# A change to a kernel

A Trainium2 kernel in Tile. Each change is traced through the code before it is run; then its result is given, and at the end why.

## The inputs

From the reference program:

~~~python
D_MODEL = 1024
BATCH = 1
SEQ = 1024
DEPTH = 1
N_META = 16
HGRN_HEAD_V = 128
HGRN_WIDTH = D_MODEL // 2
HGRN_HEADS = HGRN_WIDTH // HGRN_HEAD_V
HGRN_EXPAND = 128
HGRN_KDIM = HGRN_HEADS * HGRN_EXPAND
CHUNK = 64
POOL_WINDOWS = (2, 4, 8, 16)
POOL_GROUPS = len(POOL_WINDOWS)
POOL_WIDTH = D_MODEL // 2
POOL_GROUP_DIM = POOL_WIDTH // POOL_GROUPS
D_FF = 2816
CONV_WIDTH = 3
EPS = 1e-6
LOG_FLOOR = 1e-30
SPLITS = (HGRN_KDIM, HGRN_KDIM, HGRN_WIDTH, HGRN_WIDTH, POOL_WIDTH, D_MODEL, D_MODEL)
IN_COLS = sum(SPLITS)
kernel_name = "hybrid_hgrn2_pool_convffn_trunk"
_drawn_inputs = setup_inputs
def setup_inputs(seed: int = 0) -> dict:
    key = jax.random.key(seed)
    ks = jax.random.split(key, 24)
    nrm = lambda k, shape, s: jax.random.normal(k, shape, jnp.float32) * s
    gain = lambda k, shape: 1.0 + nrm(k, shape, 0.05)
    return {
        "x": nrm(ks[0], (BATCH, SEQ, D_MODEL), 1.0),
        "meta_tokens": nrm(ks[1], (N_META, D_MODEL), 1.0),
        "mix_norm_pre": gain(ks[2], (DEPTH, D_MODEL)),
        "mix_norm_post": gain(ks[3], (DEPTH, D_MODEL)),
        "w_in": nrm(ks[4], (DEPTH, D_MODEL, IN_COLS), D_MODEL ** -0.5),
        "hgrn_lower_bounds": nrm(ks[5], (DEPTH, HGRN_KDIM), 0.5),
        "hgrn_out_norm": gain(ks[6], (DEPTH, HGRN_WIDTH)),
        "w_branch_hgrn": nrm(ks[7], (DEPTH, HGRN_WIDTH, D_MODEL), HGRN_WIDTH ** -0.5),
        "pool_proj": nrm(ks[8], (DEPTH, POOL_GROUPS, POOL_GROUP_DIM, POOL_GROUP_DIM), POOL_GROUP_DIM ** -0.5),
        "pool_scale": gain(ks[9], (DEPTH, POOL_WIDTH)),
        "w_branch_pool": nrm(ks[10], (DEPTH, POOL_WIDTH, D_MODEL), POOL_WIDTH ** -0.5),
        "w_out": nrm(ks[11], (DEPTH, D_MODEL, D_MODEL), D_MODEL ** -0.5),
        "ffn_norm_pre": gain(ks[12], (DEPTH, D_MODEL)),
        "ffn_norm_post": gain(ks[13], (DEPTH, D_MODEL)),
        "ffn_w_gate": nrm(ks[14], (DEPTH, D_MODEL, D_FF), D_MODEL ** -0.5),
        "ffn_w_up": nrm(ks[15], (DEPTH, D_MODEL, D_FF), D_MODEL ** -0.5),
        "ffn_conv_w": nrm(ks[16], (DEPTH, CONV_WIDTH, D_FF), CONV_WIDTH ** -0.5),
        "ffn_conv_b": nrm(ks[17], (DEPTH, D_FF), 0.02),
        "ffn_w_down": nrm(ks[18], (DEPTH, D_FF, D_MODEL), D_FF ** -0.5),
    }
def setup_inputs(seed=0):
    import zlib
    import numpy as np
    out = dict(_drawn_inputs(seed))
    spreads = {}
    factors = {'ffn_conv_b': 4.908}
    for name, (base, spread) in spreads.items():
        noise = np.random.default_rng([zlib.crc32(name.encode()), seed]).standard_normal(out[name].shape)
        drawn = base * np.exp(spread * noise) if base else spread * noise
        out[name] = __import__('jax').numpy.asarray(drawn.astype(out[name].dtype))
    for name, factor in factors.items():
        out[name] = (out[name] * factor).astype(out[name].dtype)
    return out
~~~

## The kernel

This version passes the check below. Parts that the changes do not touch are left out, as marked.

~~~python
from contextlib import ExitStack
import concourse.bass as bass
import concourse.tile as tile
from concourse import mybir
from concourse.masks import make_identity
from concourse._compat import with_exitstack
F32 = mybir.dt.float32
F32R = mybir.dt.float32r
U8 = mybir.dt.uint8
AF = mybir.ActivationFunctionType
ALU = mybir.AluOpType
P = 128
D = 1024
SEQ = 1024
NM = 16
L = SEQ + NM
KD = D // P
HALO = 2
T0 = NM - HALO
TQ = L - T0
CW = TQ // 3
HEADS = 4
B = 32
# ... lines 24 to 32 left out
HT = 514
EARLY = 4
EARLY_F = 6
KEPT = 9
EARLY_G = 2
SUMS_AT = {5: (2,), 6: (2, 1), 8: (3,), 9: (1, 3), 10: (1, 4), 11: (4, 0), 12: (0, 0)}
FM_SLOTS = 24
# ... lines 40 to 51 stand in the diff
ROWS = [[(HALO, P), (HALO + P, P), (0, HALO)]]
ROWS += [[(HALO + (3 * c + i - 1) * P, P) for i in range(3)] for c in (1, 2)]
CH_Q = [(0, CW), (CW, CW), (2 * CW, CW)]
@with_exitstack
def trunk_kernel(ctx: ExitStack, tc: tile.TileContext, x, meta_tokens, mix_norm_pre,
                 mix_norm_post, w_in, hgrn_lower_bounds, hgrn_out_norm, w_branch_hgrn,
# ... lines 58 to 62 left out
    const = ctx.enter_context(tc.tile_pool(name="const", bufs=1))
    upool = ctx.enter_context(tc.tile_pool(name="upool", bufs=2))
    wst = ctx.enter_context(tc.tile_pool(name="wst", bufs=3))
    sm = ctx.enter_context(tc.tile_pool(name="sm", bufs=4))
    PSUM = bass.MemoryType.PSUM
    stage = {}
    def open_pool(key, bufs, space=bass.MemoryType.SB):
        stage[key] = ExitStack()
        cnt[0] += 1
        stage[key, "p"] = stage[key].enter_context(
            tc.tile_pool(name=f"{key}{cnt[0]}", bufs=bufs, space=space, reuse_waits="tile"))
    def close_pool(*keys):
        for key in keys:
            stage[key].close()
    dram = ctx.enter_context(tc.tile_pool(name="dram", bufs=1, space=bass.MemoryType.DRAM))
    def nm(s):
# ... lines 79 to 85 stand in the diff
        return stage["ps", "p"].tile([P, 512], F32, tag="ps", name=nm(name))
    def pair(name):
        return stage["pf", "p"].tile([P, 1024], F32, tag="pf", name=nm(name))
    def pair_banks(name="pt"):
        t = pair(name)
        return t[:, :512], t[:, 512:]
    def wraw_tile():
        return wst.tile([P, 1024], F32, tag="wraw", name=nm("wraw"), bufs=NRAW)
    def small(shape, name, tag, bufs=4):
        return sm.tile(shape, F32, tag=tag, name=nm(name), bufs=bufs)
    def rr(a):
        return a.bitcast(F32)
    open_pool("fm", FM_SLOTS)
    open_pool("ps", 8, PSUM)
    eps_t = const.tile([P, 1], F32, name="eps_t")
    dve.memset(eps_t, EPS)
    act.activation(small([P, 1], "std", "ns"), eps_t, AF.Sqrt)
    ident = const.tile([P, P], F32, name="ident")
    make_identity(nc, ident)
    onesm = const.tile([P, P], F32, name="onesm")
# ... lines 106 to 110 left out
    def wsplit(src, n_k, n_c, eng=dve, raw=None):
        if raw is None:
            raw = wst.tile([P, n_k * n_c], F32, tag="wraw", name=nm("wraw"), bufs=NRAW, padded_shape=[P, 1024])
        if src is not None:
            nc.sync.dma_start(raw.rearrange("p (k c) -> p k c", k=n_k), src)
        hi = wst.tile([P, n_k * n_c], F32R, tag="whi", name=nm("whi"), padded_shape=[P, 1024])
        lo = wst.tile([P, n_k * n_c], F32R, tag="wlo", name=nm("wlo"), padded_shape=[P, 1024])
        act.copy(hi, raw)
        eng.tensor_tensor(lo, raw, rr(hi), ALU.subtract)
        return (hi.rearrange("p (k c) -> p k c", k=n_k), lo.rearrange("p (k c) -> p k c", k=n_k))
    class Loader:
        def __init__(self, srcs, get=wsplit):
            self.srcs, self.get, self.got, self.at = srcs, get, [], 0
            self.ahead()
        def ahead(self):
            while len(self.got) < min(len(self.srcs), self.at + AHEAD):
                self.got.append(self.get(*self.srcs[len(self.got)]))
# ... lines 128 to 130 left out
    def wblock(w, k0, n_k, c0, n_c):
        return w[k0 * P : (k0 + n_k) * P, c0 : c0 + n_c].rearrange("(k p) c -> p k c", p=P)
    def mm3(ps, a, b, first, last):
        (ahi, alo), (bhi, blo) = a, b
        pe.matmul(ps, ahi, bhi, start=first, stop=False)
        pe.matmul(ps, ahi, blo, start=False, stop=False)
        pe.matmul(ps, alo, bhi, start=False, stop=last)
    def proj(w, col, n_k, xs, chunks, ws=None, name="pj"):
        if ws is None:
            ws = wsplit(wblock(w, 0, n_k, col, P), n_k, P)
        whi, wlo = ws
        banks = [bank(name) for _ in chunks]
        for k in range(n_k):
            for (lo, n), ps in zip(chunks, banks):
# ... lines 145 to 147 left out
            for (lo, n), ps in zip(chunks, banks):
                xhi, _ = xs(k, lo, n)
                pe.matmul(ps[:, :n], wlo[:, k, :], xhi, start=False, stop=(k == n_k - 1))
        return banks
    class Strassen:
        ORDER = ("P1", "P2", "P6", "P5", "P3", "P7", "P4")
        SECOND = ("P5", "P3", "P7")
        MOVING = dict(P1="b11", P2="b21", P3="b22", P4="t4", P5="t1", P6="t2", P7="t3")
        n_kept = 0
        def __init__(self, units, run, early, quarters, span, put, whole, keep=None):
            self.units, self.run, self.early, self.bq = units, run, early, quarters
            self.span, self.put, self.whole, self.keep = span, put, whole, keep
            self.raws, self.sums, self.p1s, self.halves = {}, {}, {}, {}
# ... lines 161 to 163 left out
            for u in run:
                self.seq += [(u, p) for p in self.ORDER if u >= early or p not in ("P1", "P2")]
            self.got, self.at, self.prompt = [], 0, []
        def ahead(self, n):
            while len(self.got) < min(len(self.seq), self.at + n):
                i = len(self.got)
                if i < 2 * self.n_kept:
# ... lines 171 to 174 left out
                    continue
                if i % 2 == 0:
                    self.hi = wst.tile([P, 1024], F32R, tag="whi", name=nm("whi"))
                    self.lo = wst.tile([P, 1024], F32R, tag="wlo", name=nm("wlo"))
# ... lines 179 to 181 left out
                act.copy(hi, src)
                (pool_e if 4 <= i < 2 * self.early else dve).tensor_tensor(lo, src, rr(hi), ALU.subtract)
                self.got.append((hi, lo))
        def load_first(self, u):
            w, c = self.units[u]
            t = wraw_tile()
            nc.sync.dma_start(t.rearrange("p (k c) -> p k c", k=KD), wblock(w, 0, KD, c, P))
            v = t.rearrange("p (k c) -> p k c", k=KD)
            self.raws[u, "first"] = (v[:, :4], v[:, 4:])
        def load_unit(self, u):
# ... lines 192 to 195 left out
            for h in range(2):
                t = wraw_tile()
                v = t.rearrange("p (k c) -> p k c", k=4)
                self.loaded = nc.sync.dma_start(v, wblock(w, 4 * h, 4, c, 2 * P))
# ... lines 200 to 202 left out
            sa, sb = slot(1024, name="swa"), slot(1024, name="swb")
            s1, s2, s3, s4 = (t[:, i * 512 : (i + 1) * 512].rearrange("p (k c) -> p k c", k=4)
                              for t in (sa, sb) for i in range(2))
# ... lines 206 to 209 left out
            self.sums[u] = (s1, s2, s3, s4)
        def operand(self, u, p):
            if (u, "first") in self.raws and p in ("P1", "P2"):
                return self.raws[u, "first"][p == "P2"]
            if p in ("P1", "P2", "P4"):
                return self.raws[u, "raw"][("P1", "P2", "P4").index(p)]
            return self.sums[u][("P5", "P6", "P7", "P3").index(p)]
        def product(self, u, p, then=None):
            assert self.seq[self.at] == (u, p)
# ... lines 219 to 229 stand in the diff
                    pe.matmul(x[:, o : o + w], whi[:, k, :], xh[:, c : c + w], start=(k == 0), stop=False)
                    pe.matmul(x[:, o : o + w], whi[:, k, :], xl[:, c : c + w], start=False, stop=False)
                for c, o, w in cuts:
                    pe.matmul(x[:, o : o + w], wlo[:, k, :], xh[:, c : c + w], start=False, stop=(k == 3))
            x = x[:, o0 : o0 + n]
            if then and self.prompt:
                then(x)
                self.ahead(self.prompt.pop(0) - self.at)
# ... lines 238 to 242 left out
        def half(self, key, i, n, name):
            if key not in self.halves:
                self.halves[key] = slot(2 * HT, name=name)
            return self.halves[key][:, i * HT : i * HT + n]
# ... lines 247 to 252 left out
        def first(self, u):
# ... lines 254 to 256 left out
            return (lambda: self.product(u, "P1", lambda x: act.copy(self.p1s[u], x)),
# ... lines 258 to 263 left out
        def rest(self, u):
            p1 = u2 = self.p1s[u]
            own = slice(self.span(u)[2] - HT + HALO, self.span(u)[2])
# ... lines 267 to 276 left out
        def finish(self):
            for i, u in enumerate(self.run):
# ... lines 279 to 284 left out
    def halves_tmp(n):
        t = slot(8 * n, name=nm("tt"))
        return [t[:, i * 4 * n : (i + 1) * 4 * n].rearrange("p (k t) -> p k t", k=4) for i in range(2)]
    def parts(q, d, bq):
        n = 4 // len(bq[q])
        return [(slice(i * n, (i + 1) * n), t[:, :, d]) for i, t in enumerate(bq[q])]
    def put(q, src, d, eng, bq=None):
# ... lines 292 to 305 stand in the diff
        put("t4", t4, d, dve, bq)
        yield
    def row_rstd(ssq, rows, tag):
        std = small([P, 1], "std", tag + "s")
        act.activation(std[:rows], ssq[:rows], AF.Sqrt, bias=eps_t[:rows], scale=1.0 / D)
        rstd = small([P, 1], "rstd", tag + "r")
        dve.reciprocal(rstd[:rows], std[:rows])
        return rstd
    def norm_steps(row, rows, gbc):
        ssq = small([P, 1], "ssq", "nq")
# ... lines 316 to 319 left out
        for j in range(2):
            n = slice(j * 512, (j + 1) * 512)
# ... lines 322 to 325 left out
    def feature_steps(un, rows, uhi, ulo, t_at, more=None):
        for j in range(2):
# ... lines 328 to 333 left out
            act.copy(h, src)
# ... lines 335 to 339 left out
    def to_features(*args):
        for _ in feature_steps(*args):
            pass
    uhi_f, ulo_f = ubig(F32R, "uhi"), ubig(F32R, "ulo")
    uhi = uhi_f.rearrange("p (k t) -> p k t", k=KD)
    ulo = ulo_f.rearrange("p (k t) -> p k t", k=KD)
    WIN = w_in[0]
    CQ, CF, CI, CG, CV, CA, CB = 0, 512, 1024, 1536, 2048, 2560, 3584
    row_tiles = [(0, NM)] + [(NM + P * i, P) for i in range(NCH)]
    def load_row(t0, rows):
        row = slot(D, name="row")
        src = meta_tokens[:, :] if t0 == 0 else x[0, t0 - NM : t0 - NM + rows, :]
        nc.sync.dma_start(row[:rows], src)
        return row
    def load_wi(j):
        raw = slot(1024, name="wiraw")
        nc.sync.dma_start(raw.rearrange("p (k c) -> p k c", k=2), wblock(WIN, 2 * j, 2, CI, 512))
# ... lines 357 to 365 left out
    NPR = 4 * KF + 3 * HEADS
    for at, n, src in ((0, 3 * KF, ffn_conv_w[0].rearrange("j (f p) -> (j f) p", p=P)),
                       (3 * KF, KF, ffn_conv_b[0].rearrange("(f p) -> f p", p=P)),
                       (4 * KF, HEADS, hgrn_lower_bounds[0].rearrange("(h p) -> h p", p=P)),
                       (4 * KF + HEADS, HEADS, hgrn_out_norm[0].rearrange("(h p) -> h p", p=P)),
                       (4 * KF + 2 * HEADS, HEADS, pool_scale[0].rearrange("(h p) -> h p", p=P))):
        nc.sync.dma_start(prow[at : at + n], src)
    par = const.tile([P, NPR], F32, name="par")
    cvw = par[:, : 3 * KF].rearrange("p (j f) -> p j f", j=3)
    cvb = par[:, 3 * KF : 4 * KF]
    lbt, ong, psc = (par[:, 4 * KF + i * HEADS : 4 * KF + (i + 1) * HEADS] for i in range(3))
    lb = const.tile([P, HEADS], F32, name="lb")
    oml = const.tile([P, HEADS], F32, name="oml")
    def params():
# ... lines 380 to 382 left out
        gam = const.tile([P, HEADS], F32, name="gam")
        gsum = const.tile([P, HEADS], F32, name="gsum")
# ... lines 385 to 392 left out
    def warm(n):
        for _ in range(n):
            pe.matmul(junk_bank[:, :P], onesm, ident, start=True, stop=True)
    wi = []
    def split_wi(raw):
        if len(wi) < 3:
            hi, lo = (wst.tile([P, 1024], F32R, tag=t, name=nm(t)) for t in ("whi", "wlo"))
        else:
            hi, lo = slot(1024, F32R, "wihi"), slot(1024, F32R, "wilo")
        act.copy(hi, raw)
# ... lines 403 to 405 left out
    def meta_features():
        um.append(slot(KD * 2 * B, F32R, "um").rearrange("p (k t) -> p k t", k=KD))
        act.copy(um[0][:, :, :B], rr(uhi[:, :, :B]))
        dve.tensor_copy(um[0][:, :, B:], rr(ulo[:, :, :B]))
    def v_mm(ps, t0, k):
        hi, lo = wi[k // 2]
        c = slice((k % 2) * 512, (k % 2) * 512 + 512)
        if t0:
            mm3(ps[:, :], (uhi[:, k, t0 : t0 + P], ulo[:, k, t0 : t0 + P]), (hi[:, c], lo[:, c]), k == 0, k == KD - 1)
        else:
            if k < KD - 1:
                pe.matmul(ps[: 2 * B], um[0][:, k], hi[:, c], start=(k == 0), stop=False)
            pe.matmul(ps[:NM], uhi[:, k, :NM], lo[:, c], start=False, stop=False)
            if k == KD - 1:
# ... lines 420 to 427 stand in the diff
            nc.sync.dma_start(vd[(t0 - NM) // P], v)
    uns = {}
    def v_norm(i):
        if i < len(vtiles):
            uns[i] = norm_rows(rows_in[i], vtiles[i][1], g1)
    t12 = {}
    def sums_of(t0):
        a = slice(t0 - 512, t0 - 512 + P)
        t1, t2 = t12[a.start] = halves_tmp(P)
        def more(j, src):
# ... lines 438 to 440 left out
            else:
                dve.tensor_tensor(t2, src, t1, ALU.subtract)
        return more
    def v_feat(i):
        if i < len(vtiles):
# ... lines 446 to 452 stand in the diff
    mtmps = slot(P + len(LEVELS) * P // 2, name="mtmps")
    mtmp = mtmps[:, :P]
    def own_blocks(dst, src, n):
        for i in range(P // B):
            r = slice(i * B, (i + 1) * B)
# ... lines 458 to 463 left out
    own_blocks(mbase, mtmp, B)
    for i, h in enumerate(LEVELS):
# ... lines 466 to 471 left out
        masks[h] = const.tile([P, B // 2], U8, name=f"mask{h}")
        own_blocks(masks[h], mt, B // 2)
    again = const.tile([P, L], U8, name="again")
    pool_e.memset(again, 1)
    pool_e.memset(again[:, 0:1], 0)
    pool_e.memset(again[:, NM:].rearrange("p (c t) -> p c t", c=NCH)[:, :, 0:1], 0)
    def V(c, h):
        return heads[h]["v"][:, c * P : (c + 1) * P]
    def u_all(k, lo, n):
        return uhi[:, k, lo : lo + n], ulo[:, k, lo : lo + n]
    def u_q(k, lo, n):
        return uhi[:, k, T0 + lo : T0 + lo + n], ulo[:, k, T0 + lo : T0 + lo + n]
    def blocks(t, lo, h):
        return t[:, lo:L].rearrange("p (b two h) -> p b two h", two=2, h=h)
    heads = [dict() for _ in range(HEADS)]
    sgs = {}
    def post_f(h, pf):
        kk, b, f, f2 = slot(L, name="kk"), slot(L, name="b"), slot(L, name="f"), slot(L, name="f2")
        for (lo, n), ps in zip(CH_ALL, pf):
# ... lines 491 to 502 left out
    def post_q(h, pq):
        q = slot(L, name="q")
        for (lo, n), ps in zip(CH_ALL, pq):
            act.activation(q[:, lo : lo + n], ps[:, :n], AF.Copy, scale=oml[:, h : h + 1])
        heads[h]["q"] = q
    def head_steps(h):
        q, kk, b, lf = (heads[h][z] for z in ("q", "kk", "b", "f"))
# ... lines 510 to 515 stand in the diff
        near = small([P, NCH * B], "near", "near", 2)
        pool_e.memset(near, 0.0)
        pool_e.memset(scm, 0.0)
        def level_in(lv):
            lo = 0 if 2 * lv <= NM else NM
            nb = (L - lo) // (2 * lv)
            d = slot(L, name="d")
# ... lines 523 to 531 left out
        def level_mm(lv, qk):
            ps = bank("sl")
            half = lv >= B
            for c in range(NCH):
                t = NM + c * P
                if half:
# ... lines 538 to 541 left out
                    continue
                for i in range(P // B):
                    own = qk[:, t + i * B : t + (i + 1) * B]
                    rhs = own.rearrange("p (b two h) -> p b two h", two=2, h=lv)[:, :, 1, :]
                    pe.matmul(ps[i * B : (i + 1) * B, c * B // 2 : (c + 1) * B // 2], own, rhs, start=True, stop=True)
            pm = None
            if 2 * lv <= NM:
                pm = bank("sm")
                rhs = qk[:, :NM].rearrange("p (b two h) -> p b two h", two=2, h=lv)[:, :, 1, :]
                pe.matmul(pm[:NM, : NM // 2], qk[:, :NM], rhs, start=True, stop=True)
            return ps, pm
        def level_out(lv, ps, pm):
            if lv >= B:
                o3 = sc.rearrange("p (c t) -> p c t", c=NCH)
                p3 = ps[:, : NCH * lv].rearrange("p (c h) -> p c h", c=NCH)
                for i in range(P // (2 * lv)):
                    n = 2 * lv * i
                    act.copy(o3[n : n + lv, :, n + lv : n + 2 * lv], p3[n : n + lv])
                return
            n = B // 2
# ... lines 562 to 564 left out
            if pm is not None:
                dve.copy_predicated(scm.rearrange("p (b two h) -> p b two h", two=2, h=lv)[:, :, 1, :],
                                    masks[lv][:NM, : NM // 2].rearrange("p (b h) -> p b h", h=lv),
                                    pm[:NM, : NM // 2].rearrange("p (b h) -> p b h", h=lv))
        pend = []
        for pair in ((2, 4), (8, 16), (32, 64)):
# ... lines 571 to 573 left out
            for o_ in outs:
                level_out(*o_)
        qs, kd = slot(L, name="qs"), slot(L, name="kd")
        act.activation(qs, b, AF.Exp)
        for t0, n, w in ((0, 1, NM), (NM, NCH, P)):
# ... lines 579 to 582 left out
        ebl = small([P, NCH], "ebl", "ebl", 2)
        act.activation(ebl.rearrange("p (c t) -> p c t", t=1),
                       b[:, NM:L].rearrange("p (c t) -> p c t", t=P)[:, :, P - 1 : P], AF.Exp)
        dve.tensor_tensor(kd, kd, kk, ALU.mult)
        dve.tensor_tensor(qs, qs, q, ALU.mult)
        e1 = slot(L, name="e1")
        lo2 = lf.rearrange("p (b two) -> p b two", two=2)[:, :, 1]
        act.activation(e1[:, : L // 2], lo2, AF.Exp)
        act.activation(e1[:, L // 2 :], lo2, AF.Exp, scale=-1.0)
        q2 = q.rearrange("p (b two) -> p b two", two=2)[:, :, 1]
        k2 = kk.rearrange("p (b two) -> p b two", two=2)[:, :, 1]
        dve.tensor_tensor(q2, q2, e1[:, : L // 2], ALU.mult)
        dve.tensor_tensor(k2, k2, e1[:, L // 2 :], ALU.mult)
        yield
        kt = slot(NCH * P, name="kt")
        for j in range(2):
            pt = bank("pt")
            for i in range(4):
                t = NM + (4 * j + i) * P
                pe.transpose(pt[:, i * P : (i + 1) * P], kd[:, t : t + P], ident)
# ... lines 603 to 609 stand in the diff
            for i in range(P // B):
                own = slice(NM + c * P + i * B, NM + c * P + (i + 1) * B)
                pe.matmul(ps[i * B : (i + 1) * B, c * B : (c + 1) * B], kk[:, own], q[:, own], start=True, stop=True)
        near3 = near.rearrange("p (c t) -> p c t", c=NCH)
        dve.copy_predicated(near3, mbase.rearrange("p (o t) -> p o t", o=1).to_broadcast([P, NCH, B]),
                            ps[:, : NCH * B].rearrange("p (c t) -> p c t", c=NCH))
        for i in range(P // B):
            r = slice(i * B, (i + 1) * B)
            act.copy(sc.rearrange("p (c i t) -> p c i t", c=NCH, i=P // B)[r, :, i, :], near3[r])
        pm = bank("sm")
        pe.matmul(pm[:NM, :NM], kk[:, :NM], q[:, :NM], start=True, stop=True)
        dve.copy_predicated(scm, mbase[:NM, :NM], pm[:NM, :NM])
# ... lines 622 to 628 stand in the diff
            cs = [c for c in range(4 * j, 4 * j + 4) if c < NCH - 1]
            for c in cs:
                i = c - 4 * j
                pe.matmul(ps[:, i * P : (i + 1) * P], kt[:, c * P : (c + 1) * P], V(c, h), start=True, stop=True)
            for c in cs:
                i = c - 4 * j
                dve.scalar_tensor_tensor(st[:, (c + 1) * P : (c + 2) * P], st[:, c * P : (c + 1) * P],
# ... lines 636 to 646 stand in the diff
            for i in range(4):
                c = 4 * j + i
                t = NM + c * P
                pe.matmul(ps[:, i * P : (i + 1) * P], V(c, h), sc[:, c * P : (c + 1) * P], start=True, stop=False)
                pe.matmul(ps[:, i * P : (i + 1) * P], st[:, c * P : (c + 1) * P], qs[:, t : t + P],
                          start=False, stop=True)
            act.copy(o[:, HALO + j * 512 : HALO + (j + 1) * 512], ps)
        act.activation(rs, o, AF.Square)
        yield
        for lo, n in CH_Q:
# ... lines 657 to 660 left out
        dve.scalar_tensor_tensor(o, o, ong[:, h : h + 1], rs, ALU.mult, ALU.mult)
        sg = sgs[h]
        dve.tensor_tensor(o, o, sg, ALU.mult)
        heads[h] = dict(o=o)
    sgd = dram.tile([EARLY_G, P, TQ], F32, name="gscr")
    def post_g(h, pg):
# ... lines 667 to 683 stand in the diff
    def pool_split(g):
        w = POOL_WINDOWS[g]
        cur, vp = pooled[g]
        if w > T0 + 1:
            c1 = small([P, 1], "c1", "c1", 2)
            dve.tensor_reduce(c1, vp[:, 0 : T0 + 1], mybir.AxisListType.X, ALU.add)
            dve.tensor_scalar(cur[:, T0 : T0 + 1], c1, float(w) / (T0 + 1), None, ALU.mult)
        dve.scalar_tensor_tensor(cur[:, T0:L], cur[:, T0:L], 1.0 / w, vp[:, T0:L], ALU.mult, ALU.subtract)
        pin[g] = split(cur[:, T0:L], "pl")
    def split(src, name):
        hi, lo_ = slot(TQ, F32R, name + "h"), slot(TQ, F32R, name + "l")
        act.copy(hi, src)
        dve.tensor_tensor(lo_, src, rr(hi), ALU.subtract)
        return hi, lo_
    def post_pp(g, pp):
        a, b_ = slot(TQ, F32R, "phi"), slot(TQ, F32R, "plo")
        for (lo, n), ps in zip(CH_Q, pp):
            act.activation(a[:, lo : lo + n], ps[:, :n], AF.Copy, scale=psc[:, g : g + 1])
            dve.scalar_tensor_tensor(b_[:, lo : lo + n], ps[:, :n], psc[:, g : g + 1], rr(a[:, lo : lo + n]),
# ... lines 703 to 714 stand in the diff
        else:
            nc.sync.dma_start(sd[2 * u + i, :, HT:], g)
    def load_gate(d, b, m):
        d[m] = slot(TQ, name="sa")
        nc.sync.dma_start(d[m], sd[b * KD + m])
    def post_branch(d, m, qa):
        for (lo, n), ps in zip(CH_Q, qa):
# ... lines 722 to 726 left out
        return phi[k][:, lo : lo + n], plo[k][:, lo : lo + n]
    jobs = []
    def job(kind, i):
        if kind == "F":
            return (wblock(WIN, 0, KD, CF + i * P, P), KD, u_all, CH_ALL, lambda r: post_f(i, r))
        if kind == "Q":
# ... lines 733 to 740 stand in the diff
                    lambda r: post_pp(i, r))
        if kind == "BA":
            return (wblock(w_branch_hgrn[0], 0, HEADS, i * P, P), HEADS, a_x, CH_Q, lambda r: post_branch(sas, i, r))
# ... lines 744 to 750 stand in the diff
        steps[0] += 1
        for n, o_ in enumerate(staged):
            at = 3 + n * STAGE_IN[0] // STAGE_IN[1]
            if steps[0] == at + 1:
                for d, t in zip(job_d[o_], wsplit(None, KD, P, raw=raws_j.pop(o_))):
                    nc.sync.dma_start(d, rr(t.rearrange("p k c -> p (k c)")))
        for n, o_ in enumerate(staged):
            if steps[0] == 3 + n * STAGE_IN[0] // STAGE_IN[1]:
                raws_j[o_] = slot(1024, name="jraw")
                nc.sync.dma_start(raws_j[o_].rearrange("p (k c) -> p k c", k=KD), job(*o_)[0])
    def job_weights(src, n_k, n_c, o_):
        if o_ not in job_d:
            return wsplit(src, n_k, n_c)
        both = []
        for tag, d in zip(("whi", "wlo"), job_d[o_]):
            t = wst.tile([P, 1024], F32R, tag=tag, name=nm(tag))
# ... lines 767 to 779 stand in the diff
            [rr(u[:, 4 * i : 4 * i + 4, c]) for u in (uhi, ulo)] for i, c in ((0, a), (1, a), (0, b), (1, b)))
        if a.start in t12:
            t1, t2 = t12[a.start]
        else:
            t1, t2 = halves_tmp(d.stop - d.start)
            dve.tensor_tensor(t2, b12l, b11l, ALU.subtract)
            dve.tensor_tensor(t1, b12h, b11h, ALU.subtract)
            dve.tensor_tensor(t1, t1, t2, ALU.add)
            dve.tensor_tensor(t2, b22h, t1, ALU.subtract)
            dve.tensor_tensor(t2, t2, b22l, ALU.add)
            yield
        put("t1", t1, d, dve, gq)
        put("t2", t2, d, dve, gq)
        dve.tensor_tensor(t1, t2, b11h, ALU.subtract)
        dve.tensor_tensor(t1, t1, b11l, ALU.subtract)
        dve.tensor_tensor(t2, b21h, t2, ALU.subtract)
        dve.tensor_tensor(t2, t2, b21l, ALU.add)
        yield
        put("t3", t1, d, dve, gq)
# ... lines 799 to 806 stand in the diff
        warm(WARM)
        n0, n1 = (norm_steps(rows_in[i], P, g1) for i in range(2))
        next(n0)
        un0 = next(n0)
        f0 = feature_steps(un0, P, uhi, ulo, vtiles[0][0])
# ... lines 812 to 844 left out
        for i in range(2, len(vtiles)):
            ps = bank("pv")
            for k in range(KD):
# ... lines 848 to 853 left out
            if i == 4:
                meta_features()
            v_norm(i + 4)
            if i == 3:
                params()
# ... lines 859 to 865 stand in the diff
                next(sums[j], None)
            v_out(ps, vtiles[i][0])
        gates.load_first(0)
        gates.load_first(1)
        gates.ahead(2)
        for h in range(EARLY_G):
            src, n_k, xs, chunks, post = job("G", h)
            r = proj(None, 0, n_k, xs, chunks, ws=gl.next(), name="pg")
            for j in SUMS_AT.get(9 + 2 * h, ()):
                next(sums[j], None)
            post(r)
            if h == 0:
                gates.load_first(2)
                gates.ahead(4)
            for j in SUMS_AT.get(10 + 2 * h, ()):
                next(sums[j], None)
        close_pool("ps")
        open_pool("pf", 4, PSUM)
        gates.load_first(3)
        for e in range(0, EARLY, 2):
            p = gates.start_pair(e)
            for f in [f[i] for i in range(2) for f in p]:
                f()
                for j in SUMS_AT.get(13, ()) if e == 0 else ():
                    next(sums[j], None)
    gates.finish()
    close_pool("pf")
    open_pool("ps", 8, PSUM)
    loader = Loader([job(*o_)[:2] + (P, o_) for o_ in order if o_[0].isupper()], job_weights)
    def split_z(c, k):
        t = slot(2 * 3 * P, F32R, "zc")
        zs = []
        for t0, n, o in [(HALO, 2 * P, 0), (0, B, 4 * P)] if c == 0 else [(ROWS[c][0][0], 3 * P, 0)]:
            zc = t[:, o : o + 2 * n].rearrange("p (h t) -> p h t", h=2)
            act.copy(zc[:, 0], z[k][:, t0 : t0 + n])
# ... lines 901 to 903 left out
    kept_d = [[dram.tile([P, 1024], F32, name=f"kept{p}{h}") for h in "hl"] for p in range(KEPT)]
    WG, WU = ffn_w_gate[0], ffn_w_up[0]
    stock = []
    def region(i):
        if not stock:
            stock.append(ubig(F32, "stock"))
        return stock[0][:, i * L : i * L + 1024]
    def keep_load(p, i):
        if p < 6:
            e, k = p // 2 * 2, p % 2 * 4
            srcs = [wblock(WG, k, 4, 2 * P * (e + j), P) for j in range(2)]
        else:
            srcs = [wblock(WG, 4, 4, P, P), wblock(WU, 0, 4, 0, P)]
        for j, src in enumerate(srcs):
            nc.sync.dma_start(region(i)[:, j * 512 : j * 512 + 512].rearrange("p (k c) -> p k c", k=4), src)
    def keep_split(p, i):
        hi, lo = region(2 + p % 2).bitcast(F32R), region(4 + p % 2).bitcast(F32R)
        act.copy(hi, region(i))
        dve.tensor_tensor(lo, region(i), rr(hi), ALU.subtract)
        for d, t in zip(kept_d[p], (hi, lo)):
# ... lines 924 to 933 left out
    def keep_unit():
        for h in range(2):
            nc.sync.dma_start(region(6 + h).rearrange("p (k c) -> p k c", k=4), wblock(WG, 4 * h, 4, 0, 2 * P))
    keeps = [lambda: (keep_load(0, 0), keep_load(1, 1))]
    for p_ in range(6):
        keeps.append(lambda p=p_: (keep_split(p, p % 2), keep_load(p + 2, p % 2) if p < 4 else None))
# ... lines 940 to 949 stand in the diff
        if kind == "sa":
            ahl[i] = split(heads[i]["o"], "a")
            continue
        if kind == "c":
            after["F", i]()
            continue
        if kind == "h":
            if i not in gens:
                gens[i] = head_steps(i)
            next(gens[i], None)
            continue
# ... lines 961 to 975 stand in the diff
    if TRUNC:
        close_pool("ps", "fm")
        return
    hs = dram.tile([TQ, D], F32, name="hscr")
    close_pool("ps")
    open_pool("pf", 4, PSUM)
    Q = 4 * HT
    v1, v2 = ubig(F32R, "v1", 4 * Q), ubig(F32R, "v2", 4 * Q)
    fq = {}
    for t, names in ((v1, ("b11h", "b11l", "b21h", "b21l")), (v2, ("b22h", "b22l", "t1h", "t1l"))):
        for i, n in enumerate(names):
            fq[n] = [t[:, i * Q : (i + 1) * Q].rearrange("p (k t) -> p k t", k=4)]
    def add_quarters(*names):
        for q in names:
            for h in "hl":
                fq[q + h] = [slot(2 * HT, F32R, q + h).rearrange("p (k t) -> p k t", k=2) for _ in range(2)]
    g2 = gain_bc(mix_norm_post, "g2")
    g3 = gain_bc(ffn_norm_pre, "g3")
    wlos = [dram.tile([P, D], F32, name=f"wlos{k}") for k in range(KD)]
    def wo_parts(c, k):
        if c == 0:
            hi, lo = wsplit(wblock(w_out[0], k, 1, 0, D), 1, D, pool_e)
# ... lines 998 to 1001 left out
        hi, lo = (wst.tile([P, D], F32R, tag=t, name=nm(t)) for t in ("whi", "wlo"))
        nc.sync.dma_start(rr(lo), wlos[k])
        act.copy(hi, raw)
        return [t.rearrange("p (k c) -> p k c", k=1) for t in (hi, lo)]
    turns = [list(range(KD)), [5, 6, 7, 4, 3, 2, 1, 0], [2, 1, 0, 3, 4, 5, 6, 7]]
    steps = [(c, k) for c in range(3) for k in turns[c]]
    def wo_step(c, k):
        i = steps.index((c, k))
        if c > 0 and i % KD < 3:
# ... lines 1011 to 1015 left out
    def load_res(t0, n):
        row = slot(D, name="row2")
        nc.sync.dma_start(row[:n], x[0, t0 - HALO : t0 - HALO + n, :] if t0 else meta_tokens[T0:NM, :])
        return row
    def t_tmp(n, name):
        return slot(n, name=nm(name))
    def to_quarters(un, t_at, n, banks):
# ... lines 1023 to 1026 left out
        b12, b22 = (b_[:, : 4 * n].rearrange("p (k t) -> p k t", k=4) for b_ in banks)
        if t_at < HT:
            for src, q in ((b12, "b11"), (b22, "b21")):
                put(q, src, slice(t_at, t_at + n), dve)
            return
        d = slice(t_at - HT + HALO, t_at - HT + HALO + n)
        t1, t2 = halves_tmp(n)
        c12, c22 = halves_tmp(n)
        act.copy(c12, b12)
        act.copy(c22, b22)
        def rest():
            combine(dve, t1, c12, ALU.subtract, "b11", d)
            dve.tensor_tensor(t2, c22, t1, ALU.subtract)
            put("t2", t2, d, dve)
            dve.tensor_tensor(c12, c22, c12, ALU.subtract)
            put("t1", t1, d, dve)
            put("b22", c22, d, dve)
            put("t3", c12, d, dve)
            negdiff(t2, t2, "b21", d)
            return lambda: put("t4", t2, d, dve)
        return rest
    def combine(eng, dst, src, op, q, d):
        for h in "hl":
# ... lines 1050 to 1056 left out
    def next_z(n):
        for i in range(len(z_at), min(len(z_at) + n, 3 * KD)):
            z_at[i] = split_z(*steps[i])
    def mix_tile(s_, w, x_, i):
        (whi, wlo), zs = w, z_at[s_]
        k = s_ % KD
        t0, m = ROWS[s_ // KD][i]
        zc = zs[m < P]
        t0 -= ROWS[s_ // KD][0][0] * (m == P)
        for j in range(2):
            n = slice(j * 512, (j + 1) * 512)
            if m == P:
                t = slice(t0, t0 + P)
                mm3(x_[:, n], (zc[:, 0, t], zc[:, 1, t]), (whi[:, 0, n], wlo[:, 0, n]), k == 0, k == KD - 1)
            else:
                both, hi = zc.rearrange("p h t -> p (h t)"), zc[:, 0]
                if k < KD - 1:
                    pe.matmul(x_[: 2 * B, n], both, whi[:, 0, n], start=(k == 0), stop=False)
                pe.matmul(x_[:B, n], hi, wlo[:, 0, n], start=False, stop=False)
                if k == KD - 1:
                    pe.matmul(x_[: 2 * B, n], both, whi[:, 0, n], start=False, stop=True)
    class Rows:
# ... lines 1079 to 1081 left out
        def take(self, i):
            m1, ssq, n = slot(D, name="m1"), small([P, 1], "ssq2", "mq", 6), self.at[i][1]
            x_ = self.x[i]
            if n < P:
                both = slot(D, name="both")
                act.copy(both[:n], x_[B : B + n])
# ... lines 1088 to 1094 left out
        def add(self, i):
            m1, (t0, n) = self.m[i], self.at[i]
            rstd = row_rstd(self.ssq[i], n, "m")
            dve.scalar_tensor_tensor(m1[:n], m1[:n], rstd[:n], rows.pop(t0)[:n], ALU.mult, ALU.add)
            nc.sync.dma_start(hs[t0 : t0 + n, :], m1[:n])
        def norm(self, i):
            m1, ssq, un, n = self.m[i], small([P, 1], "ssq", "nq"), slot(D, name="un"), self.at[i][1]
# ... lines 1102 to 1113 left out
    ysum = [dram.tile([P, 7, 512], F32, name=f"ysum{k}") for k in range(KH)]
    wsum = [dram.tile([P, 4, 512], F32, name=f"wsum{k}") for k in range(KH)]
# ... lines 1116 to 1127 left out
    def sum_w(k):
# ... lines 1129 to 1132 left out
        for n, (d, src) in enumerate(((0, up_[:, 1]), (1, dn[:, 1]), (3, wsum[k][:, 0]), (2, wsum[k][:, 3]))):
# ... lines 1134 to 1143 left out
    def span(up):
        return (2, 0, HT - 2) if up else (0, 254, HT)
    gs, ya_ = {}, {}
    def gate_tile(m):
        if m not in gs:
            gs[m] = slot(2 * HT, name="g")
        return gs[m]
    def conv(m):
        a, g = slot(SEQ, name="y"), gs[m]
        ya_[m] = a.rearrange("p (h t) -> p h t", h=2)
        dve.tensor_scalar(a, g[:, 2 : 2 + SEQ], cvw[:, 2, m : m + 1], cvb[:, m : m + 1], ALU.mult, ALU.add)
        for j in (1, 0):
            dve.scalar_tensor_tensor(a, g[:, j : j + SEQ], cvw[:, j, m : m + 1], a, ALU.mult, ALU.add)
        act.activation(a, a, AF.Gelu_apprx_tanh)
    def put_ffn(u, i, h, a, b, c=None):
        j, up = UNITS[u]
        m = 2 * j + i
        d = ffn.half(("u", u), 1, HT - HALO, "w") if up else gate_tile(m)[:, HT * h : HT + (SEQ - HT + HALO) * h]
# ... lines 1162 to 1183 left out
    ffn = Strassen([((ffn_w_up if up else ffn_w_gate)[0], 2 * j * P) for j, up in UNITS], RUN, EARLY_F, fq,
                   lambda u: span(UNITS[u][1]), put_ffn, whole_ffn,
                   lambda u: gate_tile(2 * UNITS[u][0])[:, HT:])
    kept_tags = iter(["wraw", "wraw", "wraw", "wlo"] + ["whi", "wlo"] * KEPT)
    def kept_tiles(p):
        both = []
        for d in kept_d[p]:
            tag = next(kept_tags)
            t = wst.tile([P, 1024], F32 if tag == "wraw" else F32R, tag=tag, name=nm("kept"), **({"bufs": NRAW} if tag == "wraw" else {}))
# ... lines 1193 to 1201 left out
    def load_ops(s_, k):
# ... lines 1203 to 1205 left out
        lft, rgt = slice(0, 512), slice(512, 1024)
        if s_ == 3:
            t = loads[s_, k] = wst.tile([P, 1024], F32, tag="wlo", name=nm("yw"))
# ... lines 1209 to 1214 left out
            y, w = wst.tile([P, 1024], F32, tag="whi", name=nm("yt")), wraw_tile()
# ... lines 1216 to 1242 left out
            tiles_ = [pair("pm") for _ in range(3)]
# ... lines 1244 to 1340 left out
        held[k] = (hi[:, :512], lo[:, :512]), (hi[:, 512:], lo[:, 512:])
    items = [(s_, k) for s_ in range(3) for k in range(KH)]
    held = {}
# ... lines 1344 to 1420 left out
        for i, (n, ps) in enumerate(parts_of(banks[t])):
# ... lines 1422 to 1447 left out
    for i, (shape, dtype) in enumerate(_OUTS):
# ... lines 1449 to 1455 left out
~~~

## The check

Each version is built for the chip and then run in the instruction-level simulator with its race detector on. The run must end, and the outputs must be finite and agree with the reference within bounds. A version can fail by a data race, a semaphore race, a deadlock, NaN or inf, wrong values, a read of memory that it has not written, or a refusal by the build. The simulator fills memory that was never written with NaN and refuses most reads of bytes that still belong to an earlier tile. Tile gives a tile its slot at its first write; tiles of one tag take their slots in the order in which the code first writes them, while other ready work may be reordered; a deadlock over slots is found when the kernel is built.

## Change 1, to the kernel above

~~~diff
--- before.py
+++ after.py
@@ -40,12 +40,14 @@
 NRAW = 3
 ZA = 4
 AHEAD = 3
-ORDER = ("F0 c0 Q0 h0 F1 h0 c1 Q1 h0 h1 F2 h1 c2 h0 Q2 h1 h2 G2 h0 h1 h2 h0 F3 h0 h2 c3 PV0 h1 h2 h1 Q3 h3 h1 "
-         "h3 h1 PV1 h3 sp0 PV2 h2 h3 sa1 sp1 sp2 PP0 h2 PV3 h2 h3 sp3 PP1 h0 G3 h3 PP2 h3 PP3 BB0 h2 BB1 BB2 "
-         "sa2 BB3 h3 BB4 BB5 sa0 sa3 BA0 BA1 BB6 BA2 BB7 BA3 BA4 BA5 BA6 BA7")
-KEEP_AT = "BB0 BB1 BB2 BB3 BB4 BB5 BA0 BA1 BB6 BA2 BB7"
-STAGE_IN = (11, 10)
-NOT_STAGED = (("F", 0), ("Q", 0), ("G", 3))
+ORDER = ("F0 c0 Q0 h0 F1 c1 h0 v0 Q1 h1 h0 v1 sp0 sp1 F2 h1 PP0 Q2 c2 h1 h0 v2 h2 PP1 h1 sp2 F3 h0 h1 v3 "
+         "h0 h2 h0 PP2 h1 h2 c3 sp3 Q3 h3 h1 h3 h2 PP3 h2 h3 h2 h1 BB0 sa1 BB1 h3 BB2 h3 h3 BB3 h2 BB4 "
+         "BB5 h3 h0 BB6 sa0 BB7 h3 h2 sa2 sa3 BA0 BA1 BA2 BA3 BA4 BA5 BA6 BA7")
+KEEP_LAST = 11
+SPILL = 8
+GATE_RUN = range(KD + 3)
+STAGE_IN = (2, 1)
+NOT_STAGED = (("F", 0), ("Q", 0))
 WARM = 10
 TRUNC = False
 CH_ALL = [(0, 348), (348, 346), (694, 346)]
@@ -79,7 +81,7 @@
         cnt[0] += 1
         return f"{s}_{cnt[0]}"
     def slot(n, dtype=F32, name="s"):
-        return stage["fm", "p"].tile([P, n], dtype, tag="fm", name=nm(name), padded_shape=[P, L])
+        return stage["fm", "p"].tile([P, n], dtype, tag="fm", name=nm(name), padded_shape=[P, NM + SEQ + NM])
     def ubig(dtype, name, n=KD * L):
         return upool.tile([P, n], dtype, tag="u", name=nm(name), padded_shape=[P, KD * L])
     def bank(name="ps"):
@@ -219,11 +221,11 @@
             x = pair(p)
             self.at += 1
             whi, wlo = self.got[self.at - 1]
-            q = self.MOVING[p]
+            q, bq = self.MOVING[p], self.bq(u) if callable(self.bq) else self.bq
             c0, o0, n = self.span(u) if p not in self.SECOND else (HALO, 0, HT - HALO)
             cuts = [(c0, o0, 512 - o0), (c0 + 512 - o0, 512, n - 512 + o0)][: 1 + (n + o0 > 512)]
             for k in range(4):
-                xh, xl = (self.bq[q + h][k * len(self.bq[q + h]) // 4] for h in "hl")
+                xh, xl = (bq[q + h][k * len(bq[q + h]) // 4] for h in "hl")
                 kk = k % xh.shape[1]
                 xh, xl = xh[:, kk, :], xl[:, kk, :]
                 for c, o, w in cuts:
@@ -292,14 +294,14 @@
         for (ks, hi), (_, lo) in zip(parts(q + "h", d, bq or fq), parts(q + "l", d, bq or fq)):
             act.copy(hi, src[:, ks])
             eng.tensor_tensor(lo, src[:, ks], rr(hi), ALU.subtract)
-    def halo(bq):
-        d = slice(0, HALO)
+    def halo(bq, n=HALO):
+        d = slice(0, n)
         b11h, b11l, b21h, b21l = (rr(bq[q + h][0][:, :, d]) for q in ("b11", "b21") for h in "hl")
         for h, src in (("h", b11h), ("l", b11l)):
             for ks, t in parts("t2" + h, d, bq):
                 dve.tensor_copy(t, src[:, ks])
         yield
-        t4 = small([P, 4 * HALO], "halo", "halo", 2).rearrange("p (k t) -> p k t", k=4)
+        t4 = slot(4 * n, name="halo").rearrange("p (k t) -> p k t", k=4)
         dve.tensor_tensor(t4, b21h, b11h, ALU.subtract)
         dve.tensor_tensor(t4, t4, b11l, ALU.subtract)
         dve.tensor_tensor(t4, t4, b21l, ALU.add)
@@ -420,8 +422,10 @@
                 pe.matmul(ps[: 2 * B], um[0][:, k], hi[:, c], start=False, stop=True)
     def v_out(ps, t0):
         if t0 == 0:
-            act.copy(vmeta[:NM], ps[B : B + NM])
-            dve.tensor_tensor(vmeta[:NM], vmeta[:NM], ps[:NM], ALU.add)
+            v = slot(512, name="v")
+            act.copy(v[:NM], ps[B : B + NM])
+            dve.tensor_tensor(v[:NM], v[:NM], ps[:NM], ALU.add)
+            nc.sync.dma_start(vmd, v[:NM])
         else:
             v = slot(512, name="v")
             act.copy(v, ps)
@@ -446,7 +450,7 @@
             t0, rows = vtiles[i]
             to_features(uns[i], rows, uhi, ulo, t0, sums_of(t0) if t0 >= NM + 5 * P else None)
     vd = dram.tile([NCH, P, 512], F32, name="vscr")
-    vmeta = const.tile([P, 512], F32, name="vmeta")
+    vmd = dram.tile([NM, 512], F32, name="vmscr")
     LEVELS = (2, 4, 8, 16)
     masks = {}
     mbase = const.tile([P, B], U8, name="mbase")
@@ -510,6 +514,8 @@
         heads[h]["v"] = slot(NCH * P, name="vh")
         nc.sync.dma_start(heads[h]["v"].rearrange("p (c v) -> p c v", c=NCH),
                           vd[:, :, h * P : (h + 1) * P].rearrange("c p v -> p c v"))
+        vmeta = small([NM, P], "vm", "vm", 2)
+        nc.sync.dma_start(vmeta, vmd[:, h * P : (h + 1) * P])
         sc = slot(NCH * P, name="sc")
         scm = small([NM, NM], "scm", "scm", 2)
         pool_e.memset(sc, 0.0)
@@ -603,7 +609,7 @@
             act.copy(kt[:, j * 512 : (j + 1) * 512], pt)
         pm = bank("pt")
         pe.transpose(pm[:NM, :P], kd[:, :NM], ident)
-        ktm = small([NM, P], "ktm", "ktm", 2)
+        ktm = small([NM, P], "ktm", "ktm", 1)
         act.copy(ktm, pm[:NM, :P])
         ps = bank("sb")
         for c in range(NCH):
@@ -622,7 +628,7 @@
         yield
         st = slot(NCH * P, name="st")
         ps = bank("ds")
-        pe.matmul(ps[:, :P], ktm, vmeta[:NM, h * P : (h + 1) * P], start=True, stop=True)
+        pe.matmul(ps[:, :P], ktm, vmeta, start=True, stop=True)
         act.copy(st[:, :P], ps[:, :P])
         for j in range(2):
             ps = bank("ds")
@@ -636,11 +642,10 @@
                                          ebl[:, c : c + 1], ps[:, i * P : (i + 1) * P], ALU.mult, ALU.add)
         yield
         o, rs = slot(TQ, name="o"), slot(TQ, name="rs")
-        if h < EARLY_G:
-            sgs[h] = slot(TQ, name="sg")
-            nc.sync.dma_start(sgs[h], sgd[h])
+        sgs[h] = slot(TQ, name="sg")
+        nc.sync.dma_start(sgs[h], sgd[h] if h < EARLY_G else sd[2 * KD + h - EARLY_G])
         pm = bank("po")
-        pe.matmul(pm[:, :NM], vmeta[:NM, h * P : (h + 1) * P], scm, start=True, stop=True)
+        pe.matmul(pm[:, :NM], vmeta, scm, start=True, stop=True)
         act.copy(o[:, :HALO], pm[:, T0:NM])
         for j in range(2):
             ps = bank("po")
@@ -667,17 +672,13 @@
         sg = slot(TQ, name="sg")
         for (lo, n), ps in zip(CH_Q, pg):
             act.activation(sg[:, lo : lo + n], ps[:, :n], AF.Sigmoid)
-        if h < EARLY_G:
-            nc.sync.dma_start(sgd[h], sg)
-        else:
-            sgs[h] = sg
+        nc.sync.dma_start(sgd[h], sg)
     pooled, pin = {}, {}
     phi, plo = [None] * HEADS, [None] * HEADS
-    def post_pv(g, pv):
+    def pool_load(g):
         w = POOL_WINDOWS[g]
         vp, cur = slot(L, name="vp"), slot(L, name="cur")
-        for (lo, n), ps in zip(CH_ALL, pv):
-            act.copy(vp[:, lo : lo + n], ps[:, :n])
+        nc.sync.dma_start(vp, pvd[g])
         dve.tensor_tensor_scan(cur[:, :w], vp[:, :w], vp[:, :w], 0.0, ALU.add, ALU.bypass)
         dve.tensor_tensor_scan(cur[:, w:], vp[:, w:], vp[:, : L - w], cur[:, w - 1 : w], ALU.add, ALU.subtract)
         pooled[g] = (cur, vp)
@@ -703,12 +704,17 @@
                                      ALU.mult, ALU.subtract)
         phi[g], plo[g] = a, b_
     sas, sbs, z = {}, {}, {}
-    sd = dram.tile([2 * KD, P, TQ], F32, name="sscr")
+    pvd = dram.tile([HEADS, P, L], F32, name="pvscr")
+    sbd = dram.tile([KD, P, TQ], F32, name="sbscr")
+    sd = dram.tile([2 * KD + HEADS - EARLY_G, P, TQ], F32, name="sscr")
     def put_gate(u, i, h, a, b, c=None):
-        g = slot(HT - HALO * h, name="sg")
+        g = slot(a.shape[-1], name="sg")
         dve.tensor_tensor(g, a, b, ALU.add)
         if c is not None:
             dve.tensor_tensor(g, g, c, ALU.add)
+        if u > KD:
+            nc.sync.dma_start(pvd[2 * (u - KD - 1) + i, :, 512 * h + NM * h : NM + 512 + 512 * h], g)
+            return
         act.activation(g, g, AF.Sigmoid)
         if h == 0:
             nc.sync.dma_start(sd[2 * u + i, :, :HT], g)
@@ -733,8 +739,6 @@
             return (wblock(WIN, 0, KD, CQ + i * P, P), KD, u_all, CH_ALL, lambda r: post_q(i, r))
         if kind == "G":
             return (wblock(WIN, 0, KD, CG + i * P, P), KD, u_q, CH_Q, lambda r: post_g(i, r))
-        if kind == "PV":
-            return (wblock(WIN, 0, KD, CV + i * P, P), KD, u_all, CH_ALL, lambda r: post_pv(i, r))
         if kind == "PP":
             return (pool_proj[0, i].rearrange("(k c) d -> c k d", k=1), 1,
                     lambda k, lo, n: (pin[i][0][:, lo : lo + n], pin[i][1][:, lo : lo + n]), CH_Q,
@@ -744,7 +748,7 @@
         return (wblock(w_branch_pool[0], 0, HEADS, i * P, P), HEADS, p_x, CH_Q, lambda r: post_branch(sbs, i, r))
     order = ORDER.split()
     order = [(o_[:-1], int(o_[-1])) for o_ in order]
-    staged = [o_ for o_ in order if o_ not in NOT_STAGED and (o_[0] in ("F", "Q", "PV") or o_[0] == "G" and o_[1] >= EARLY_G)]
+    staged = [o_ for o_ in order if o_ not in NOT_STAGED and (o_[0] in ("F", "Q"))]
     job_d = {o_: [dram.tile([P, 1024], F32, name=f"{o_[0]}{o_[1]}{h}") for h in "hl"] for o_ in staged}
     steps, raws_j = [0], {}
     def stage_job():
@@ -767,13 +771,16 @@
             nc.sync.dma_start(rr(t), d)
             both.append(t.rearrange("p (k c) -> p k c", k=n_k))
         return both
-    gq = {}
+    gq, vq = {}, {}
     for q, i, t0 in (("b11", 0, T0), ("b21", 1, T0), ("b22", 1, T0 + 512)):
         for h, u in (("h", uhi), ("l", ulo)):
             gq[q + h] = [u[:, 4 * i : 4 * i + 4, t0 : t0 + HT]]
+            vq[q + h] = gq[q + h] if q == "b22" else [u[:, 4 * i : 4 * i + 4, : NM + 512]]
     def two_halves(q):
+        e = T0 if q in ("t2", "t4") else 0
         for h in "hl":
-            gq[q + h] = [slot(2 * HT, F32R, q + h).rearrange("p (k t) -> p k t", k=2) for _ in range(2)]
+            vq[q + h] = [slot(2 * (e + HT), F32R, q + h).rearrange("p (k t) -> p k t", k=2) for _ in range(2)]
+            gq[q + h] = [t[:, :, e:] for t in vq[q + h]]
     def gate_steps(d):
         a, b = (slice(T0 + d.start + o, T0 + d.stop + o) for o in (0, 512))
         (b11h, b11l), (b21h, b21l), (b12h, b12l), (b22h, b22l) = (
@@ -799,8 +806,10 @@
         put("t4", t2, d, dve, gq)
         yield
     ds = [slice(HALO + i * P, HALO + (i + 1) * P) for i in range(4)]
-    gates = Strassen([(WIN, c + 2 * P * j) for c in (CA, CB) for j in range(KD // 2)], range(KD), EARLY, gq,
-                     lambda u: (0, 254, HT), put_gate, lambda u, i: stage_job())
+    gates = Strassen([(WIN, c + 2 * P * j) for c in (CA, CB) for j in range(KD // 2)] + [(WIN, CG + EARLY_G * P)]
+                     + [(WIN, CV + 2 * P * j) for j in range(2)],
+                     GATE_RUN, EARLY, lambda u: vq if u > KD else gq,
+                     lambda u: (0, 248, NM + 512) if u > KD else (0, 254, HT), put_gate, lambda u, i: stage_job())
     vb = [bank("pv") for _ in range(2)]
     E = mybir.EngineType
     with tc.manual_schedule(engines={E.Activation, E.DVE, E.PE}):
@@ -859,7 +868,7 @@
             if i == 5:
                 for q in ("t2", "t1", "t3", "t4"):
                     two_halves(q)
-                sums = [halo(gq)] + [gate_steps(d) for d in ds]
+                sums = [halo(vq, NM)] + [gate_steps(d) for d in ds]
             if i == len(vtiles) - 1:
                 gl = Loader([job("G", h)[:2] + (P,) for h in range(EARLY_G)])
             for j in SUMS_AT.get(i, ()):
@@ -940,10 +949,15 @@
     if KEPT > 6:
         keeps[5] = lambda f=keeps[5]: (f(), keep_unit())
         keeps += [keep_sums, lambda: keep_split(6, 0), lambda: (keep_split(7, 1), keep_load(8, 0)), lambda: keep_split(8, 0)]
-    keep_at = KEEP_AT.split()
+    keep_at = [f"{o_[0]}{o_[1]}" for o_ in order if o_[0].isupper()]
+    keep_at = keep_at[1 + max(keep_at.index(o_) for o_ in keep_at if o_[0] in "FQG"):][-KEEP_LAST:]
+    keep_n = {o_: (n + 1) * len(keeps) // len(keep_at) - n * len(keeps) // len(keep_at) for n, o_ in enumerate(keep_at)}
     z0 = []
     gens, after = {}, {}
     for kind, i in order:
+        if kind == "v":
+            pool_load(i)
+            continue
         if kind == "sp":
             pool_split(i)
             continue
@@ -961,15 +975,19 @@
         src, n_k, xs, chunks, post = job(kind, i)
         if kind in ("BA", "BB"):
             load_gate(sas if kind == "BA" else sbs, kind == "BB", i)
+            if kind == "BA" and i < SPILL:
+                sbs[i] = slot(TQ, name="sb")
+                nc.sync.dma_start(sbs[i], sbd[i])
         ws = loader.next()
         if (kind, i) == ("BA", KD - 1):
             z0 = [split_z(0, k) for k in range(ZA)]
         banks = proj(None, 0, n_k, xs, chunks, ws=ws, name="p" + kind.lower())
         loader.ahead()
         after[kind, i] = post(banks)
-        while keeps and keep_at and keep_at[0] == f"{kind}{i}":
-            keep_at.pop(0)
+        for _ in range(keep_n.get(f"{kind}{i}", 0)):
             keeps.pop(0)()
+        if kind == "BB" and i < SPILL:
+            nc.sync.dma_start(sbd[i], sbs.pop(i))
         if kind == "BA":
             dve.tensor_tensor(sas[i], sas[i], sbs[i], ALU.add)
             z[i] = sas[i]
~~~

### Trace

1. The diff, hunk by hunk.
   - Constants: new `ORDER`, `KEEP_LAST`, `SPILL`, `GATE_RUN = range(11)`, `STAGE_IN`, `NOT_STAGED`.
   - `slot`: pad 1040 to 1056 columns (tag `fm`, 24 slots).
   - `product`: `bq` may be chosen per unit.
   - `halo`: width `n`, `t4` moved from `sm` to `fm`.
   - `v_out`, `vmd`, `head_steps`: meta V goes through DRAM into tag `vm` (2 bufs); `ktm` goes from 2 bufs to 1; `sgs` is always loaded.
   - `post_g`, `pool_load`, `put_gate`, `pvd`, `sbd`, `sd`: results through DRAM; `PV` jobs removed; fewer staged jobs.
   - `vq`, `two_halves`, `gates`: three more units.
   - Keep schedule, `v` steps, the spill and reload of `sbs`.

2. Space. `fm` grows 24 * 16 * 4 = 1536 bytes per partition. `vm` adds 2 * 512 = 1024. Removed are `vmeta` at 2048, one `ktm` at 512 and two `halo` buffers of 32 bytes. The net is 1536 + 1024 - 2048 - 512 - 64 = -64, so the build needs no more than before.

3. Operand columns for units 9 and 10. `vq` b11 and b21 are `u[..., : 528]`, times 0 to 527. For t2 and t4, e = T0 = 14, so a slot holds 2 * (14 + 514) = 1056 columns, exactly the new pad. `gq` is the view `[:, :, 14:]`. `gate_steps` writes gq columns 2 + 128i, which are vq columns 16 + 128i; `halo(vq, NM)` writes columns 0 to 15. Together 0 to 527 are written, and gq columns 0 and 1 are vq columns 14 and 15. For t1 and t3 columns 0 and 1 stay unwritten, but `SECOND` starts at c0 = HALO.

4. Does a matmul cross a bank with span (0, 248, 528)? The cuts are (0, 248, 264) and (264, 512, 264): PSUM columns 248..511 and 512..775, one bank each. For `SECOND` the slice keeps one cut, (2, 0, 512). b22 begins at time 526, so column 2 is time 528 = NM + 512. Old units keep 254 and 514. `own` is `slice(16, 528)`, 512 wide.

5. Destinations. Unit 8 writes `sd[16 + i]`, of 18 planes, columns 0..513 and 514..1025; `sd[2 * KD + h - EARLY_G]` reads 16 and 17 for heads 2 and 3, whose weights start at CG + 256. The sigmoid is applied, as in `post_g`. Units 9 and 10 write `pvd[0..3]`, h = 0 at 0:528 and h = 1 at 528:1040, then return before the sigmoid. `vp` reads all 1040. Every byte has a writer, and Tile tracks the DRAM tiles.

6. Could `half` be too narrow? It gives `slot(2 * HT)` and columns `i * HT : i * HT + n`. With i = 0 and n = 528 it is in bounds; with i = 1 at n = 528 it would end at 1042, past 1028, and a neighbour at 514 would overlap 514..527. The lines that call it inside `first` and `rest` are left out. The printed caller, `put_ffn`, uses key `("u", u)` with i = 1 and belongs to `ffn`. This stays an unresolved risk.

7. Unit sequence. Four early units give 8 products, then 4 * 5 and 7 * 7, so 77. The count is odd: i = 76 allocates a hi/lo pair of which only one half gets an operand. The consumer `self.got[self.at - 1]` takes only entries appended, so an unfilled half is not read there. Staging: six jobs (F1 to F3, Q1 to Q3) begin at steps 3, 5, ..., 13 and finish by step 14; the old eleven finished at 15, so the hook is called often enough.

8. `ORDER` dependences. Each of h0 to h3 appears 8 times, as before. Each h follows its Q and c; sp follows v, PP follows sp, BB0 follows PP3; sa0 to sa3 each follow the eighth step of their head and precede BA0. The `sbs` pop stores to `sbd[i]` after `post_branch`, and BA reloads under the same key before the add.

9. Meta V. `v[:NM]` is written by ScalarE and VectorE and sent to `vmd`; each head reloads columns h * 128. Both matmuls have 16 contraction rows at partition 0. `vm` lives from the first head step to the `po` matmul, which also reads `scm`, with 2 bufs. Under the new order h2 starts before h0's `po`, so its `vm` and `scm` wait on that matmul, which needs nothing of h2.

10. `ktm` with one buffer. h0's fifth step is followed by h1's fifth before h0's sixth, assuming one yield in the level loop. h1's `act.copy(ktm, ...)` waits for h0's first `ds` matmul. That matmul needs h0's ktm, vmeta and a PSUM bank, not h1's ktm; the h1 `pt` bank stays held, one of eight. The copy can be deferred while other ready work goes, so no cycle appears.

11. `fm` slots at F3. h0 and h1 each hold about six (kk, q, v, sc, qs, kd), h2 six (kk, b, f, q, v, sc), the pool phi/plo 0 and 1 plus pin 2, six: about 24 before F3 writes any. Is that a cycle? h0's `sb` matmuls read kk and q without needing kt, so those two can be released ahead of F3's slots. Which of F3's four are first written in `post_f` and which at the much later c3 is in lines left out. The count is tight, not shown to be fatal.

12. h0's last step takes no `fm` slot in the printed lines, and frees two, leaving 24. Tight again, with reordering closing it.

13. Early `halo` slot. t4 is first written at the second of sums[0]'s turns, when the sixteen t slots are live and the P temporaries of units 1 to 4 have finished or are finishing. Room remains.

14. Keeps. Eleven entries, and the last eleven jobs after Q3 are BB5 to BB7 and BA0 to BA7, so one each. `stock` is first needed at BB5, after the last use of uhi; `v1` follows BA7.

15. Weighing. Shapes, DRAM ranges, names and the space sum all close. What remains is the slot order of `fm` and the callers of `half`, both partly hidden; a slot deadlock would be met first, at the build. The riskiest new access is the 528-column read of vq t2 and t4, closed by `halo(vq, NM)` plus the 14-column offset in `gq`. The forecast is a pass, with a deadlock as the main alternative.

Verdict before the run: it passes the check (chance of passing: 66 in 100).

### Result

The version deadlocked.

~~~text
DeadlockException: Deadlock detected!
Tile near_539_4198 (needed by I-4199, InstMemset from kernel.py::523) is waiting for a slot of tag 'near' of pool 'sm' (bufs=2); all of that tag's slots are held by near_447_3359, near_478_3653.
Tile scm_538_4196 (needed by I-4200, InstMemset from kernel.py::524) is waiting for a slot of tag 'scm' of pool 'sm' (bufs=2); all of that tag's slots are held by scm_446_3357, scm_477_3651.
Tile stock_745_5699 (needed by I-5700, InstDMACopy from kernel.py::927) is waiting for a slot of tag 'u' of pool 'upool' (bufs=2); all of that tag's slots are held by uhi_4_86, ulo_5_87.
Tile vm_536_4193 (needed by I-4194, InstDMACopy from kernel.py::518) is waiting for a slot of tag 'vm' of pool 'sm' (bufs=2); all of that tag's slots are held by vm_444_3354, vm_475_3648.
Tile ebl_649_5032 (needed by I-5033, InstActivation from kernel.py::590) is waiting for a slot of tag 'ebl' of pool 'sm' (bufs=2); all of that tag's slots are held by ebl_531_4177, ebl_553_4272.
Tile plo_548_4230 (needed by I-4232, InstTensorScalarPtr from kernel.py::703) is waiting for a slot of tag 'fm' of pool 'fm1' (bufs=24); all of that tag's slots are held by b_457_3456, b_499_3848, cur_534_4187, d_540_4201, d_541_4207, f_458_3457, f_500_3849, kd_530_4172, kk_433_3252, kk_456_3455, kk_498_3847, phi_513_3959, phi_547_4229, plo_514_3960, q_442_3348, q_473_3642, q_521_4048, qs_529_4171, sc_445_3356, sc_476_3650, sc_537_4195, vh_443_3352, vh_474_3646, vh_535_4191.
Tile whi_603_4646 (needed by I-4648, InstTensorCopy from kernel.py::120) is waiting for a slot of tag 'whi' of pool 'wst' (bufs=3); all of that tag's slots are held by whi_519_4044, whi_545_4225, whi_561_4363.
Tile pt_570_4390 (needed by I-4391, InstMatmult from kernel.py::611) is waiting for a slot of tag 'ps' of pool 'ps419' (bufs=8); all of that tag's slots are held by pf_557_4286, pf_558_4287, pf_559_4288, ppp_542_4213, ppp_543_4214, ppp_544_4215, pt_568_4378, pt_569_4384.
[cut]
~~~

## Trying a fix

The `fm` list is full at `plo_548`, in PP1: h0 holds six (kk, q, v, sc, qs, kd), h1 six (kk, b, f, q, v, sc), h2 eight with `d_540` and `d_541`, `phi_513`, `plo_514`, `phi_547` and `cur_534`. h1's qs, kd and two of F3's four slots precede h0's `kt`, so `pt_568` and `pt_569` cannot drain and `pt_570` gets no bank. `near_539`, `scm_538` and `vm_536` need h0's later steps. `stock_745` likely waits for the blocked F and Q jobs. The message is cut.

The new `ORDER` starts h2 while h0 and h1 are open and pool tiles pile up. Program order itself must fit: h2 after h0's seventh step, h3 after h1's, fewer pool tiles beforehand. Widening `vm` alone would leave `fm` full; reordering needs no space.

~~~diff
--- before.py
+++ after.py
@@ -41,7 +41,7 @@
 ZA = 4
 AHEAD = 3
-ORDER = ("F0 c0 Q0 h0 F1 c1 h0 v0 Q1 h1 h0 v1 sp0 sp1 F2 h1 PP0 Q2 c2 h1 h0 v2 h2 PP1 h1 sp2 F3 h0 h1 v3 "
-         "h0 h2 h0 PP2 h1 h2 c3 sp3 Q3 h3 h1 h3 h2 PP3 h2 h3 h2 h1 BB0 sa1 BB1 h3 BB2 h3 h3 BB3 h2 BB4 "
-         "BB5 h3 h0 BB6 sa0 BB7 h3 h2 sa2 sa3 BA0 BA1 BA2 BA3 BA4 BA5 BA6 BA7")
+ORDER = ("F0 c0 Q0 h0 F1 c1 h0 v0 Q1 h1 h0 sp0 F2 c2 h1 PP0 Q2 h1 h0 v1 h1 sp1 PP1 h0 h0 h0 v2 h0 sp2 "
+         "h2 h1 h1 PP2 h1 h1 F3 c3 v3 h2 sp3 h2 PP3 Q3 h2 h2 h3 BB0 h3 h2 BB1 h3 BB2 h3 h2 BB3 h3 h2 sa1 BB4 "
+         "h3 BB5 h3 BB6 sa0 BB7 h3 sa2 sa3 BA0 BA1 BA2 BA3 BA4 BA5 BA6 BA7")
 KEEP_LAST = 11
 SPILL = 8
~~~

Recounted in program order, `fm` peaks at 23 of 24, near BB0 to BB2 and h2's seventh step. At most two heads hold `near`, `scm`, `vm` or `ebl`, and one holds `ktm`. Each head keeps eight steps, every sp precedes its PP, and the last eleven jobs stay put. No space is added. Left-out lines may hold another slot, and the 528-column values, including the unprinted callers of `half`, have not yet been run. Chance of passing: 73 in 100.

The patched version passed the check.

The pass confirms the new `ORDER`, not run on a chip; the peak of 23 rests on left-out lines. It cures the fault for the check, keeps the DRAM routes and extra units, and gives up overlap of h2 with h0 and h3 with h1. "Program order itself must fit" is too strong: fitting suffices, and the kernel before the change started h2 with h0 and h1 open, three heads for the two buffers of `near` and `scm`. The "fewer pool tiles beforehand" does not hold at h2's first step: in program order either `ORDER` has six there. What shrinks most there is h0, from six tiles to its `o`. No line beyond `ORDER` needs mending.

## Why change 1 failed

The rule comes from the check: tiles of one tag take slots in code order, so a full tag closes a cycle when every tile in it is released only after a slot that is still to be given out in that tag, directly or through another tag. Here `plo_548` waits for a slot of `fm`. `kd_530` gives one up only after its transpose into `pt_570`. Of the eight banks that `pt_570` waits for, PP1's three wait for `plo_548`, while F3's three and the two `pt` banks wait for `fm` slots behind it. The original kernel also had h0, h1 and h2 open together, but its pool work began only after F3 and c3, and PP0 came after h1's last step, so no phi or plo was live then.

On a chip. The build stops while the instructions are being ordered, so no program exists and nothing reaches a chip.

The trace in hindsight. Step 11 went wrong. It counted "about 24" and closed with "h0's `sb` matmuls read kk and q without needing kt, so those two can be released". Needing no kt is not enough: they write `ps = bank("sb")`, whose slot comes after those of the `pt` banks and of PP1 and F3. The printed `bank` puts all of these in one tag, `ps`, with eight slots: 3 + 3 + 2 fills it.

The count was also taken at F3, while the first `fm` tile without a slot, `plo_548`, is PP1's. At F3 it left out the two `d` tiles of h2's first step, which the message lists as held, so program order needs 26 there and not "about 24".

Step 12 lets reordering close a count of 26 in the same way, at a place that the printed messages do not decide; the patched version makes the count fit in program order instead. Step 10 likewise treats one held bank "of eight" as harmless without counting the others, though the printed messages show no wait on `ktm`. Step 9 saw the wait on `vm` and `scm`, but its "which needs nothing of h2" is false: the bank of h0's `po` matmul comes after the `pt` banks, these drain only into `kt`, and `kt` waits in `fm`, where h2's eight tiles hold slots. Step 15 named a slot deadlock as the alternative, but did not follow it into PSUM.

To carry over. When a change reorders interleaved work over a shared slot tag, list the live tiles at each first write, and for a tile that the count needs freed check that its last reader, and the work which that reader waits for, can get every slot they need in each tag's code order, PSUM banks included.
